# A change to a kernel

A Trainium2 kernel in raw Bass. Each change is traced through the code before it is run; then its result is given, and at the end why.

## The inputs

From the reference program:

~~~python
D_MODEL = 1024
BATCH = 1
SEQ = 512
DEPTH = 2
DEC_BATCH = 8
DEC_SEQ = 1
PAST_LEN = 256
PAGE_SIZE = 128
HEAD_DIM = 64
A_WIDTH = D_MODEL // 2
A_HEADS = A_WIDTH // HEAD_DIM
A_KV_HEADS = A_HEADS // 4
KV_WIDTH = A_KV_HEADS * HEAD_DIM
CMP_BLOCK = 32
CMP_STRIDE = CMP_BLOCK // 2
SEL_BLOCK = 64
SEL_TOP = 16
WINDOW = 512
FORCE_SCORE = 1.0e4
ROT_DIM = HEAD_DIM // 4
ROPE_THETA = 500000.0
B_WIDTH = D_MODEL // 4
CONV_W = 31
C_WIDTH = D_MODEL // 4
C_HEADS = C_WIDTH // HEAD_DIM
LORA_W = 32
LORA_A = 32
LORA_G = 64
RW_SPLITS = (C_WIDTH, C_WIDTH, C_WIDTH, LORA_W, LORA_A, LORA_G)
RW_COLS = sum(RW_SPLITS)
IN_SPLITS = (A_WIDTH,) + (KV_WIDTH,) * 6 + (3 * A_HEADS, B_WIDTH, B_WIDTH, RW_COLS)
IN_COLS = sum(IN_SPLITS)
D_FF = 11 * D_MODEL // 4
RMS_EPS = 1e-6
LN_EPS = 1e-5
GN_EPS = 64e-5
kernel_name = 'nsa_conv_rwkv7_hybrid_step'
~~~

The reference program's inputs, by name, type and shape:

~~~text
x_prompt: float32 [1, 512, 1024]
x_sample: float32 [8, 1, 1024]
cache_cmp_k: float32 [2, 20, 128, 2, 64]
cache_cmp_v: float32 [2, 20, 128, 2, 64]
cache_sel_k: float32 [2, 20, 128, 2, 64]
cache_sel_v: float32 [2, 20, 128, 2, 64]
cache_win_k: float32 [2, 8, 256, 2, 64]
cache_win_v: float32 [2, 8, 256, 2, 64]
state_conv: float32 [2, 8, 30, 256]
state_shift: float32 [2, 8, 896]
state_wkv: float32 [2, 8, 4, 64, 64]
page_table: int32 [8, 2]
w_in: float32 [2, 1024, 2712]
w_out: float32 [2, 1024, 1024]
norms: float32 [2, 6, 1024]
grp_norm: float32 [2, 1024]
ffn_gate: float32 [2, 2, 1024, 2816]
ffn_up: float32 [2, 2, 1024, 2816]
ffn_down: float32 [2, 2, 2816, 1024]
cmp_pe: float32 [2, 2, 32, 64]
cmp_w: float32 [2, 2, 2048, 64]
conv_w: float32 [2, 31, 256]
conv_b: float32 [2, 256]
conv_ln_g: float32 [2, 256]
conv_ln_b: float32 [2, 256]
conv_pw: float32 [2, 256, 256]
conv_pw_b: float32 [2, 256]
rw_mu: float32 [2, 896]
rw_w0: float32 [2, 256]
rw_w2: float32 [2, 32, 256]
rw_a0: float32 [2, 256]
rw_a2: float32 [2, 32, 256]
rw_g2: float32 [2, 64, 256]
rw_kk: float32 [2, 256]
rw_ka: float32 [2, 256]
rw_rk: float32 [2, 4, 64]
rw_ln_w: float32 [2, 256]
rw_ln_b: float32 [2, 256]
~~~

## The kernel

This version passes the check below. Parts that the changes do not touch are left out, as marked.

~~~python
from contextlib import ExitStack
import concourse.bass as bass
from concourse import mybir
import numpy as np
F32 = mybir.dt.float32
F32R = mybir.dt.float32r
I32 = mybir.dt.int32
ALU = mybir.AluOpType
ACT = mybir.ActivationFunctionType
X = mybir.AxisListType.X
P = 128
DEPTH, D, SEQ, DEC = 2, 1024, 512, 8
TOK = SEQ + DEC
# ... lines 14 to 16 left out
FC = DFF // P
HD = 64
NQ, NKV = 8, 2
QT = SEQ // P
# ... lines 21 to 86 left out
UK = 8
U_UP = (0, 100)
U_DN = (44, 144)
U_IN, U_OUT, U_END = 68, 90, 168
# ... lines 91 to 97 stand in the diff
    "pool_stage": ("wc_zero", "qz_ready"),
}
SIGNALS = (
    "act_stage act_step ah_ready akv_mm akv_out bonus_in bonus_mm bonus_used cg_sig cmean cmp_out const_in "
    "conv_in conv_state_out conv_state_t croot csq cvar de_ready decayed dm_ready do_ready dp_ready dpt_out "
    "dpt_ready ds_ready dve_stage dve_step dx_mm f_half f_out fa_out fb_mm fb_out fn_ready fq_ready froot fs_done "
    "gD_in gm_ready gmean gr_ready groot gsq gu_used gvar h_ready hh_out hi_ready hq_ready hroot hs_used kd_out "
    "kd_t kkroot kksq kkss kpage_in lo_ready lora_in lora_mm lora_out lora_w_in mat_mm mats_ready mh_ready "
    "ml_ready nat_full0 nat_full1 nat_full2 nat_full3 nm_ready norms_in o_mm o_out o_used odroot om_ready "
    "osq_ready oss_ready ot_ready p_exp p_used page_in pe_in pool_stage pool_step pt_a pt_d pt_ready pv_ready "
    "pw_in pw_ready qr_ready r_ready r_used recip rest_in rope_in rot_ready rot_used rows_st rw_in s_ready sd_in "
# ... lines 109 to 132 stand in the diff
        self.n = {}
    def up(self, name, k=1):
        self.n[name] = self.n.get(name, 0) + k
        return self.n[name]
    def at(self, name):
        return self.n.get(name, 0)
def trunk(nc, a, o):
    es = ExitStack()
    with es:
# ... lines 142 to 144 left out
        def S(name):
            return sems[name]
        reached = {}
        lay = [0]
        def at(name, n):
            return n + PER[name] * lay[0]
        def stage(name):
            group = next(g for g, names in MILESTONES.items() if name in names)
            return S(group), MILESTONES[group].index(name) + 1 + lay[0] * len(MILESTONES[group])
        def reach(name):
            sem, n = stage(name)
# ... lines 156 to 161 left out
        ps = es.enter_context(nc.psum_tensor("ps", [P, 8, 512], F32))
# ... lines 163 to 181 left out
        big = over("big", at_a, 0, [P, FC * TOK])
        mix = over("mix", at_a, FC * TOK, [P, FC * TOK])
# ... lines 184 to 203 left out
        bones = cst[:, C_BONES:C_BONES + P]
        def halves(v):
            return v.rearrange("p (h n) -> p h n", h=2)
        def pair(b):
            return ps[:, b:b + 2, 0:HALF]
        def chain(eng, name, tally):
            def link(ins):
                ins.then_inc(S(name), 1)
                eng.wait_ge(S(name), at(name, tally.up(name)))
# ... lines 213 to 220 left out
        def mm_tokens(pe, bank, w, x, first, last):
            for h in range(2):
                ins = pe.matmul(ps[:, bank + h, 0:HALF], w, x[:, h * HALF:(h + 1) * HALF], start=first, stop=last)
            return ins
# ... lines 225 to 391 left out
        T_CV, T_CG, T_KC, T_VC, T_GT, T_KS, T_VS, T_KW, T_Q, T_VW, T_RW = 0, 2, 4, 5, 6, 7, 8, 9, 10, 14, 15
        ROW_TILES = (T_KC, T_VC, T_KS, T_VS, T_KW, T_VW)
        NPROJ = 22
# ... lines 395 to 399 left out
        def sp_slot(sp, u, j=None):
# ... lines 401 to 404 left out
        def sp_unit(sp, u, src, nk=UK, j=None):
# ... lines 406 to 420 left out
        def pe_unit(pe, u, bank, xh, xl, k0=0, nk=UK, first=True, last=True, j=None, wait_x=None):
# ... lines 422 to 517 left out
        def dve_out(dve, e, f, link=None):
# ... lines 519 to 677 left out
        def sp_project(sp, T, l):
# ... lines 679 to 682 left out
            for n in range(2):
                sp.dma_start(cst_in[:, n, :], a["state_conv"][L, 4 * n:4 * n + 4]
                             .rearrange("a b j n -> (a b j) n")).then_inc(S("conv_in"), 16)
# ... lines 686 to 689 left out
            sp.dma_start(rope, a["rope"]).then_inc(S("rope_in"), 16)
            for c in range(6, 9):
                sp_win_unit(sp, l, c)
            sp.wait_ge(S("conv_state_t"), at("conv_state_t", 1))
            sp.dma_start(pw, a["conv_pw"][L].rearrange("a (k p) n -> p (a k) n", p=P)).then_inc(S("pw_in"), 16)
            for c in range(9, NPROJ):
                sp_win_unit(sp, l, c)
            sp.wait_ge(S("unit_done"), at("unit_done", U_IN + NPROJ))
            sp.dma_start(shn, a["state_shift"][L].rearrange("a b n -> (a b) n")).then_inc(S("rw_in"), 16)
            for v in range(2):
                for g in range(2):
                    sp.dma_start(peN[:, v, g * HD:(g + 1) * HD], a["cmp_pe"][L, v].rearrange("a j d -> (a j) d"))\
                        .then_inc(S("pe_in"), 16)
            for name, r0, r1 in (("rw_w2", 0, 32), ("rw_a2", 32, 64), ("rw_g2", 64, 128)):
                sp.dma_start(lora[r0:r1, :], a[name][L].rearrange("a r n -> (a r) n")).then_inc(S("lora_w_in"), 16)
            sp_pages(sp, l, ("cmp_v",), (page_v,), "vpage_in")
        def pe_project(pe, T):
            for c in range(4, NPROJ):
                if c == 5:
                    pe_conv_state_in(pe)
                pe.wait_ge(S("p_used"), at("p_used", c - 1 if c >= 6 else c - 3))
                pe_unit(pe, U_IN + c, 2 * (c % 2), xnH, xnL)
                if c == 17:
                    pe_turn(pe, 0, 1)
                elif c == 19:
                    pe_conv_mean(pe, T)
# ... lines 716 to 726 stand in the diff
            for n in range(2):
                for t in range(2):
                    ins = pe.transpose(ps[:, 4, t * 240 + n * 120:t * 240 + n * 120 + 120],
                                       cst_in[:, n, t * P:(t + 1) * P], ident[0:120, 0:120])
            ins.then_inc(S("conv_state_t"), 1)
        def pe_turn(pe, first, last):
            for n in range(first, last):
                b = 6 if n < 2 else 2 * (n % 2)
                if n == 0:
                    pe.wait_ge(S("p_used"), at("p_used", 10))
# ... lines 737 to 744 stand in the diff
                    .then_inc(S("rot_ready"), 1)
        def pe_rows(pe, first, last):
            for i in range(first, last):
                m = P if i < QT else DEC
                b = 4 + 2 * (i % 2)
                if i == 0:
                    pe.wait_ge(S("p_used"), at("p_used", T_VW + 1))
                    pe.wait_ge(S("qr_ready"), at("qr_ready", 2))
                    pe.wait_ge(S("croot"), at("croot", 1))
                if i >= 2:
                    pe.wait_ge(S("r_used"), at("r_used", 2 * (i - 1)))
                for n in range(6):
                    pe.transpose(ps[0:m, b + n // 4, n % 4 * P:(n % 4 + 1) * P], proj[:, ROW_TILES[n], i * P:i * P + m],
                                 ident)
                pe.transpose(ps[0:m, b + 1, 256:256 + 3 * NQ], proj[0:3 * NQ, T_GT, i * P:i * P + m],
                             ident[0:3 * NQ, 0:3 * NQ]).then_inc(S("r_ready"), 1)
        ROT_TILES = (T_KS, T_KW, T_Q, T_Q + 1, T_Q + 2, T_Q + 3)
        def act_project(act, T, link):
            for c in range(2, NPROJ):
                if c + 2 < NPROJ:
                    act_unit(act, U_IN + c + 2)
                if c == 3:
                    act.wait_ge(S("p_used"), at("p_used", 4))
                    act.activation(sg[:, :, :], proj[:, T_CG:T_CG + 2, :], ACT.Sigmoid).then_inc(S("cg_sig"), 1)
# ... lines 769 to 819 left out
                dve.tensor_tensor(dst, dst, rtq[:, n % 2, :], ALU.add).then_inc(S("qr_ready"), 1)
# ... lines 821 to 827 left out
                pool.tensor_tensor(rtq[:, n % 2, :], proj[:, t, :], rope[:, 0, :], ALU.mult).then_inc(S("x_cos"), 1)
        def sp_rows_out(sp, T, l):
            L = slice(l, l + 1)
            names = ("cmp_k", "cmp_v", "sel_k", "sel_v", "win_k", "win_v")
            sp.wait_ge(S("r_used"), at("r_used", 2 * (QT + 1)))
            for n, name in enumerate(names):
                sp.dma_start(o[f"p_{name}"][L].rearrange("a b (i p) g d -> p (a b i) (g d)", p=P),
                             rows[:, 0:QT, n * P:(n + 1) * P]).then_inc(S("rows_st"), 16)
                if n < 4:
                    dst = o[f"s_{name}"][L].rearrange("a b t g d -> (a b t) (g d)")
                else:
                    dst = o[f"s_{name}"][L, :, PAST - 1].rearrange("a b g d -> (a b) (g d)")
                    src = a[f"cache_{name}"][L, :, 1:PAST].rearrange("a b t g d -> (a b) (t g d)")
                    sp.dma_start(o[f"s_{name}"][L, :, 0:PAST - 1].rearrange("a b t g d -> (a b) (t g d)"), src)\
                        .then_inc(S("rows_st"), 16)
                sp.dma_start(dst, rows[0:DEC, QT, n * P:(n + 1) * P]).then_inc(S("rows_st"), 16)
        def dve_conv_in(dve, T, link):
            dve.wait_ge(S("conv_state_t"), at("conv_state_t", 1))
            dve.tensor_copy(uD[:, :, :, 0:CW - 1].rearrange("p t b j -> p (t b) j"),
                            ps[:, 4, 0:480].rearrange("p (x j) -> p x j", j=CW - 1)).then_inc(S("conv_state_out"), 1)
            link(dve.memset(uP[:, :, 0:CW - 1], 0.0))
            dve.wait_ge(S("cg_sig"), at("cg_sig", 1))
            link(dve.tensor_tensor(uP[:, :, CW - 1:CW - 1 + SEQ], proj[:, T_CV:T_CV + 2, 0:SEQ], sg[:, :, 0:SEQ], ALU.mult))
            dve.tensor_tensor(uD[:, :, :, CW - 1], proj[:, T_CV:T_CV + 2, SEQ:TOK], sg[:, :, SEQ:TOK], ALU.mult)\
                .then_inc(S("u_ready"), 1)
            dve.wait_ge(S("u_ready"), at("u_ready", 1))
            dve.wait_ge(S("conv_state_out"), at("conv_state_out", 1))
        def dve_conv_taps(dve, T, first, last):
            for n in range(first, last):
# ... lines 857 to 859 left out
                if j == 0:
                    dve.tensor_scalar(cT[:, t, 0:SEQ], x, w, vec[:, V_CB + t:V_CB + t + 1], ALU.mult, ALU.add)\
                        .then_inc(S("tap"), 1)
                else:
                    dve.wait_ge(S("tap"), at("tap", n - 1))
                    dve.scalar_tensor_tensor(out=cT[:, t, 0:SEQ], in0=x, scalar=w, in1=cT[:, t, 0:SEQ],
                                             op0=ALU.mult, op1=ALU.add).then_inc(S("tap"), 1)
        def dve_conv_end(dve, T, link):
            dve.wait_ge(S("tap"), at("tap", 2 * CW))
            taps = vec[:, V_CW:V_CW + 2 * CW].rearrange("p (j t) -> p t j", t=2).unsqueeze(2)\
                .broadcast_to((P, 2, DEC, CW))
            for t in range(2):
                link(dve.tensor_tensor(dtmp[:, t], uD[:, t], taps[:, t], ALU.mult))
                link(dve.tensor_reduce(cT[:, t, SEQ:TOK], dtmp[:, t], X, ALU.add))
                link(dve.tensor_scalar(cT[:, t, SEQ:TOK], cT[:, t, SEQ:TOK], vec[:, V_CB + t:V_CB + t + 1], None,
                                       ALU.add))
            dve.sem_inc(reach("conv_ready"), 1)
# ... lines 877 to 883 stand in the diff
            for t in range(7):
                pe.transpose(ps[0:DEC + 1, 7 if t < 4 else 0, (t % 4) * P:(t % 4 + 1) * P],
                             proj[:, T_RW + t, SEQ - 1:TOK], ident)
            pe.wait_ge(S("pe_in"), at("pe_in", 64))
            for v in range(2):
                pe.transpose(ps[:, 0, 384 + v * CB:384 + (v + 1) * CB], peN[:, v, :], ident[0:CB, 0:CB])
            pe.wait_ge(S("rw_in"), at("rw_in", 16))
# ... lines 891 to 893 left out
            ins.then_inc(S("state_t"), 1)
        def act_conv_state(act, T, link):
            act.wait_ge(S("state_t"), at("state_t", 1))
# ... lines 897 to 902 left out
            act.sem_inc(reach("state_rows"), 1)
        def sp_state_out(sp, T, l):
            L = slice(l, l + 1)
            sp.wait_ge(*stage("state_rows"))
            for dst, src in ((o["p_conv"][L].rearrange("a b j n -> (a b j) n"), cout[0:CW - 1, 0:256]),
# ... lines 908 to 912 left out
                sp.dma_start(dst, src).then_inc(S("state_st"), 16)
# ... lines 914 to 919 left out
            dve.sem_inc(reach("c_centered"), 1)
# ... lines 921 to 927 left out
            dve.sem_inc(reach("c_scaled"), 1)
        def dve_conv_bias(dve, T, link):
            dve.wait_ge(S("pw_ready"), at("pw_ready", 1))
            for t in range(2):
                ins = dve.tensor_scalar(halves(cT[:, t, :]), pair(4 - 2 * t), vec[:, V_PWB + t:V_PWB + t + 1], None,
                                        ALU.add)
            link(ins)
            dve.sem_inc(reach("ob_ready"), 1)
        def dve_conv_merge(dve, T, link):
            dve.wait_ge(S("croot"), at("croot", 2))
# ... lines 938 to 943 left out
            dve.sem_inc(reach("conv_done"), 1)
        def act_conv_square(act, T, link):
            act.wait_ge(*stage("c_centered"))
            link(act.activation(sg[:, :, :], cT[:, :, :], ACT.Square))
            act.sem_inc(S("csq"), 1)
        def act_conv_root(act, T):
            act.wait_ge(S("cvar"), at("cvar", 1))
            act.activation(halves(cr[:, :]), pair(4), ACT.Sqrt, scale=1 / 256,
                           bias=cst[:, C_EPS + 1:C_EPS + 2]).then_inc(S("croot"), 1)
        def act_conv_silu(act, T, link):
            act.wait_ge(*stage("c_scaled"))
            for t in range(2):
                ins = act.activation(sg[:, t, :], cT[:, t, :], ACT.Silu, bias=vec[:, V_CLB + t:V_CLB + t + 1])
            link(ins)
            act.sem_inc(reach("c_act"), 1)
        def act_conv_sum(act, T, link):
# ... lines 960 to 965 stand in the diff
        def pe_conv_mean(pe, T):
            pe.wait_ge(*stage("conv_ready"))
            pe.wait_ge(S("conv_state_out"), at("conv_state_out", 1))
            for t in range(2):
                ins = mm_tokens(pe, 4, ones, cT[:, t, :], t == 0, t == 1)
            ins.then_inc(S("cmean"), 1)
        def pe_conv_var(pe, T):
            pe.wait_ge(S("csq"), at("csq", 1))
            for t in range(2):
                ins = mm_tokens(pe, 4, ones, sg[:, t, :], t == 0, t == 1)
            ins.then_inc(S("cvar"), 1)
        def pe_conv_pw(pe, T):
            pe.wait_ge(S("pw_in"), at("pw_in", 16))
            pe.wait_ge(*stage("c_act"))
            pe.wait_ge(S("r_used"), at("r_used", 2 * (QT + 1)))
            pe.wait_ge(S("rot_used"), at("rot_used", 6))
            for m in range(2):
                for t in range(2):
                    ins = mm_tokens(pe, 4 - 2 * m, pw[:, t, m * P:(m + 1) * P], sg[:, t, :], t == 0, t == 1)
            ins.then_inc(S("pw_ready"), 1)
        def pe_conv_sum(pe, T):
            pe.wait_ge(S("csq"), at("csq", 2))
            for t in range(2):
                ins = mm_tokens(pe, 2, ones, sg[:, t, :], t == 0, t == 1)
            ins.then_inc(S("cvar"), 1)
# ... lines 991 to 1039 left out
        def pool_compress_zero(pool, T, link):
            pool.wait_ge(S("unit_done"), at("unit_done", U_IN))
            link(pool.memset(big[:, 0:CB * P], 0.0))
            pool.sem_inc(reach("wc_zero"), 1)
        def by_phase(v):
            return v.rearrange("p (n s) -> p s n", s=CS)
        def pool_compress(pool, T, link):
            pool.wait_ge(S("unit_done"), at("unit_done", U_IN + NPROJ))
            for v in range(2):
                if v:
                    pool.wait_ge(S("win_ready"), at("win_ready", v))
                pool.tensor_copy(xc[:, :, 0:SEQ // CS], by_phase(proj[:, T_KC + v, 0:SEQ])).then_inc(S("xc_p"), 1)
                if v == 0:
                    pool.wait_ge(*stage("state_rows"))
                pool.tensor_copy(xc[:, :, XCOLS // CS:NB], by_phase(peT[:, v, :])).then_inc(S("xc_p"), 1)
        XB = (0, 1, 6, 7)
        def pe_compress_t(pe, T, v):
            if v == 0:
                pe.wait_ge(S("kpage_in"), at("kpage_in", DEC * NPAGE * 16))
                pe.wait_ge(*stage("state_rows"))
                pe.wait_ge(S("rot_used"), at("rot_used", 6))
            else:
                pe.wait_ge(S("vpage_in"), at("vpage_in", DEC * NPAGE * 16))
                pe.wait_ge(S("xc_a"), at("xc_a", 1))
                pe.wait_ge(S("xc_d"), at("xc_d", 1))
            for x in range(DEC * NPAGE):
                ins = pe.transpose(ps[:, XB[x // 4], x % 4 * P:(x % 4 + 1) * P], (page_k, page_v)[v][:, x, :], ident)
            ins.then_inc(S("xc_t"), 1)
        def pe_compress(pe, T, v):
            pe.wait_ge(S("wc_in"), at("wc_in", 32 * (v + 1)))
            pe.wait_ge(*stage("ob_ready"))
# ... lines 1071 to 1076 stand in the diff
            ins.then_inc(S("win_ready"), 1)
        def act_compress(act, T, link, v):
            act.wait_ge(S("xc_t"), at("xc_t", v + 1))
            if v:
                act.wait_ge(S("win_ready"), at("win_ready", v))
            for x in range(2):
                ins = act.activation(xc[:, :, 32 * (x + 1):32 * (x + 2)], by_phase(ps[:, x, :]), ACT.Copy)
            ins.then_inc(S("xc_a"), 1)
        def dve_compress_in(dve, T, v):
            dve.wait_ge(S("xc_t"), at("xc_t", v + 1))
            if v:
                dve.wait_ge(S("win_ready"), at("win_ready", v))
            for x in range(2):
                ins = dve.tensor_copy(xc[:, :, 32 * (x + 3):32 * (x + 4)], by_phase(ps[:, 6 + x, :]))
            ins.then_inc(S("xc_d"), 1)
        def dve_compress(dve, T, link, v):
            dve.wait_ge(S("win_ready"), at("win_ready", v + 1))
            link(dve.tensor_copy(cbias[:, v:v + 1], ps[:, 4 + v, NWIN - 1:NWIN]))
            link(dve.tensor_scalar((kcmp, vcmp)[v], ps[:, 4 + v, 0:NWIN], cbias[:, v:v + 1], None, ALU.add))
            dve.sem_inc(S("cmp_out"), 1)
        VB = (4, 5, 0)
        def pe_cmp_rows(pe, T):
            pe.wait_ge(S("cmp_out"), at("cmp_out", 2))
# ... lines 1100 to 1104 left out
            ins.then_inc(S("vc_t"), 1)
        def dve_cmp_rows(dve, T, link):
            dve.wait_ge(S("vc_t"), at("vc_t", 1))
# ... lines 1108 to 1111 left out
            dve.sem_inc(reach("vc_ready"), 1)
            dve.wait_ge(*stage("gates_ready"))
        def act_gates(act, T, link):
            act.wait_ge(S("r_used"), at("r_used", 2 * (QT + 1)))
            act.activation(gates[:, 0:QT, :], rows[:, 0:QT, 768:792], ACT.Sigmoid)
            link(act.activation(gates[0:DEC, QT, :], rows[0:DEC, QT, 768:792], ACT.Sigmoid))
            act.sem_inc(reach("gates_ready"), 1)
# ... lines 1119 to 1129 left out
        def pe_scores(pe, u):
            i, br, _ = UNITS[u]
            nk = keys_of(i, br)[0]
            q, k = (qT, kcmp) if br == CMPB else (qrT, kT[br - 1])
# ... lines 1134 to 1140 stand in the diff
                                start=True, stop=True)
            ins.then_inc(S("s_ready"), 1)
        def pe_prompt(pe, T):
            pe.wait_ge(*stage("vc_ready"))
            pe.wait_ge(S("qr_ready"), at("qr_ready", 6))
            pe_scores(pe, 0)
            pe_scores(pe, 1)
            for u, (i, br, t0) in enumerate(UNITS):
                nk, nt, kk = keys_of(i, br)
                pe.wait_ge(S("p_exp"), at("p_exp", u + 1))
                if u:
                    pe.wait_ge(S("pt_a"), at("pt_a", u))
                    pe.wait_ge(S("pt_d"), at("pt_d", u))
# ... lines 1154 to 1157 left out
                ins.then_inc(S("pt_ready"), 1)
# ... lines 1159 to 1163 left out
        def pe_values(pe, u):
            i, br, t0 = UNITS[u]
            nk, nt, kk = keys_of(i, br)
            pe.wait_ge(S("pt_a"), at("pt_a", u + 1))
            pe.wait_ge(S("pt_d"), at("pt_d", u + 1))
            k = 3 * i + br
            if t0 == 0 and k >= 2:
                pe.wait_ge(S("o_used"), at("o_used", k - 1))
# ... lines 1172 to 1229 left out
        def dve_combine(dve, T, link, k):
# ... lines 1231 to 1240 left out
            dve.tensor_tensor(dst.rearrange("p (h d) -> p h d", d=HD), src, f, ALU.mult).then_inc(S("o_used"), 1)
            dve.wait_ge(S("o_used"), at("o_used", k + 1))
            if br:
                link(dve.tensor_tensor(oacc[:, i, :], oacc[:, i, :], otmp, ALU.add))
        def dve_prompt(dve, T, link):
            dve_softmax(dve, T, link, 0)
            for u, (i, br, _) in enumerate(UNITS):
# ... lines 1248 to 1250 left out
                dve.wait_ge(S("pt_ready"), at("pt_ready", u + 1))
                if u >= 2:
                    dve.wait_ge(S("pv_ready"), at("pv_ready", u - 1))
                dve.tensor_copy(turned(PT[0:kk, u % 2, 1, :], u), turned(ps[0:kk, 5, :], u)).then_inc(S("pt_d"), 1)
# ... lines 1255 to 1258 left out
            for k in range(3 * QT):
                if DONE[k] > len(UNITS) - 2:
                    dve_combine(dve, T, link, k)
            dve.sem_inc(reach("oacc_ready"), 1)
        def dve_prompt_norm(dve, T, link):
            dve.wait_ge(*stage("oroot"))
            link(dve.reciprocal(osq, osq))
            for i in range(QT):
# ... lines 1267 to 1272 stand in the diff
                    .then_inc(S("om_ready"), 1)
            dve.wait_ge(S("om_ready"), at("om_ready", 4))
        def pe_prompt_out(pe, T):
            pe.wait_ge(*stage("on_ready"))
            for t in range(4):
                if t >= 2:
                    pe.wait_ge(S("om_ready"), at("om_ready", t - 1))
                for i in range(QT):
                    heads = oacc[:, i, t * P:(t + 1) * P]
                    ins = pe.transpose(ps[:, t % 2, i * P:(i + 1) * P], heads, ident)
                ins.then_inc(S("ot_ready"), 1)
        def pool_qz(pool, T, link):
            pool.wait_ge(S("win_ready"), at("win_ready", 2))
            pool.wait_ge(S("qr_ready"), at("qr_ready", 6))
# ... lines 1287 to 1292 left out
            pool.sem_inc(reach("qz_ready"), 1)
        def sp_decode_in(sp, T, l):
            def window(kind, dst):
                for n in range(2):
                    sp.dma_start(dst[:, 8 * n:8 * n + 8], a[f"cache_win_{kind}"][slice(l, l + 1), 4 * n:4 * n + 4]
                                 .rearrange("a b (n t) g d -> t (a b n) (g d)", t=P)).then_inc(S("wwin_in"), 16)
            sp.wait_ge(S("xc_t"), at("xc_t", 2))
            sp_pages(sp, l, ("sel_k",), (kpage,), "skpage_in")
            sp.wait_ge(*stage("gates_ready"))
            sp.dma_start(gD, gates[0:DEC, QT, :]).then_inc(S("gD_in"), 16)
            sp.wait_ge(S("pt_ready"), at("pt_ready", len(UNITS)))
# ... lines 1304 to 1401 left out
            act.sem_inc(S("de_ready"), 1)
        def act_decode(act, T, link):
# ... lines 1404 to 1410 left out
            act.wait_ge(*stage("oD_ready"))
            act.activation(oD2, oD, ACT.Square).then_inc(S("osq_ready"), 1)
            act.wait_ge(S("oss_ready"), at("oss_ready", 1))
            act.activation(small[:, 0:DEC], ps[:, 6, 0:DEC], ACT.Sqrt, scale=1 / 512, bias=cst[:, C_EPS:C_EPS + 1])\
                .then_inc(S("odroot"), 1)
        def dve_decode_max(dve, T, link, br):
            dve.wait_ge(S("ds_ready"), at("ds_ready", br + 1))
# ... lines 1418 to 1423 left out
            dve.sem_inc(S("dm_ready"), 1)
        def dve_decode_weigh(dve, T, link, br):
            nk = PAST + DEC if br else NCMP_D
            if br == 0:
                dve.wait_ge(S("gD_in"), at("gD_in", 16))
            dve.wait_ge(S("de_ready"), at("de_ready", br + 1))
# ... lines 1430 to 1432 left out
            dve.sem_inc(S("dp_ready"), 1)
        def dve_decode_turned(dve, T, link, br):
            dve.wait_ge(S("dpt_ready"), at("dpt_ready", br + 1))
            if br:
                dve.tensor_copy(dPT[:, 0:2, :], ps[:, 3, 0:128].rearrange("p (n m) -> p n m", n=2))
                link(dve.tensor_copy(dPT[0:DEC, 2, :], ps[0:DEC, 3, 128:192]))
            else:
# ... lines 1440 to 1446 stand in the diff
            dve_rw_decode(dve, T, link, 0)
            dve_decode_turned(dve, T, link, 0)
            dve_rw_keys(dve, T, link, 9)
# ... lines 1450 to 1465 left out
            dve.wait_ge(S("do_ready"), at("do_ready", 3))
# ... lines 1467 to 1470 left out
            dve.sem_inc(reach("oD_ready"), 1)
            dve.wait_ge(S("odroot"), at("odroot", 1))
# ... lines 1473 to 1478 left out
            dve.sem_inc(reach("attn_done"), 1)
        rw = proj[:, T_RW:NPROJ, :]
        xm = proj[:, 0:7, :]
        wdec, aa, gate, nkk, bb = (big[:, 6144 + 1040 * n:6144 + 1040 * (n + 1)].rearrange("p (m t) -> p m t", m=2)
                                   for n in range(5))
        tt = wks[:, 6656:7696].rearrange("p (m t) -> p m t", m=2)
# ... lines 1485 to 1498 left out
        tok = mix[:, 7 * TOK:7 * TOK + 3072]
        bst, kst, vst_ = (tok[:, 1024 * n:1024 * (n + 1)].rearrange("p (m c n) -> p m c n", m=2, c=NCH)
                          for n in range(3))
        ag = mid[:, 4 * TOK:4 * TOK + 2048].rearrange("p (m c s n) -> p m c s n", m=2, c=NCH, s=2)
        mats = fT[:, 0:4096].rearrange("p (m k c n) -> p m k c n", m=2, k=4, c=NCH)
        inv = proj[:, T_RW:NPROJ, :].rearrange("p c t -> p (c t)")
# ... lines 1505 to 1511 stand in the diff
        sk = wks[:, 8008:8024]
        pend = wks[:, 8024:8040].rearrange("p (m c) -> p m c", m=2)
        i2 = cst[:, C_I2:C_I2 + HD]
        def levels(n):
            return cst[:, C_LVL + n * HD:C_LVL + (n + 1) * HD]
        def bc4(v, n):
            return v.unsqueeze(1).broadcast_to((P, n, v.shape[1]))
        def sp_rwkv(sp, T, l):
            L = slice(l, l + 1)
            sp.wait_ge(S("rows_st"), at("rows_st", 16 * 14))
            sp.wait_ge(S("state_st"), at("state_st", 16 * 5))
            sp.wait_ge(*stage("sd_new"))
            for m in range(2):
                sp.dma_start(o["s_wkv"][L, :, 2 * m:2 * m + 2].rearrange("a b q v k -> (q v) (a b) k"),
                             sd[:, m * DEC:(m + 1) * DEC, :]).then_inc(S("wkv_st"), 16)
            sp.wait_ge(S("mat_mm"), at("mat_mm", 4))
            sp_wout(sp, l, 0, 2)
            for m in range(2):
                sp.wait_ge(S("swk_ready"), at("swk_ready", m + 1))
                sp.dma_start(o["p_wkv"][L, :, 2 * m:2 * m + 2].rearrange("a b q v k -> v (a b q) k"),
                             swk[:, m].rearrange("p (q k) -> p q k", q=2)).then_inc(S("wkv_st"), 16)
# ... lines 1533 to 1539 stand in the diff
                if x >= 2:
                    pe.wait_ge(S("lora_out"), at("lora_out", x - 1))
                for h in range(2):
                    ins = pe.matmul(ps[:, 2 + 4 * (x % 2) + h, 0:HALF], lora[r0:r1, m * P:(m + 1) * P],
                                    xm[r0:r1, 6, h * HALF:(h + 1) * HALF], start=True, stop=True)
                ins.then_inc(S("lora_mm"), 1)
# ... lines 1546 to 1558 stand in the diff
                m = x // 3
                act.wait_ge(S("lora_mm"), at("lora_mm", x + 1))
                dst = halves((wdec, aa, gate)[x % 3][:, m, :])
                src = pair(2 + 4 * (x % 2))
                if x % 3 == 2:
                    act.activation(dst, src, ACT.Copy).then_inc(S("lora_out"), 1)
# ... lines 1565 to 1576 stand in the diff
        def dve_shift(dve, T, link, tiles):
            t = slice(*tiles)
            dve.tensor_tensor(xm[:, t, 1:SEQ], rw[:, t, 0:SEQ - 1], rw[:, t, 1:SEQ], ALU.subtract)
            dve.tensor_scalar(xm[:, t, 0], rw[:, t, 0], -1.0, None, ALU.mult)
            link(dve.tensor_tensor(xm[:, t, SEQ:TOK], shT[:, t], rw[:, t, SEQ:TOK], ALU.subtract))
            for c in range(*tiles):
                ins = dve.scalar_tensor_tensor(out=xm[:, c, :], in0=xm[:, c, :], scalar=vec[:, V_MU + c:V_MU + c + 1],
                                               in1=rw[:, c, :], op0=ALU.mult, op1=ALU.add)
            link(ins)
# ... lines 1586 to 1592 stand in the diff
            link(ins)
            dve.sem_inc(reach("kk_raw"), 1)
        RW_KEY_UNIT, RW_KEY_PARTS = 4, 8
        def dve_rw_keys(dve, T, link, part):
            if part == 0:
                dve.wait_ge(S("lora_out"), at("lora_out", 6))
# ... lines 1599 to 1604 left out
            elif part < 6:
                if part == 2:
                    dve.wait_ge(S("kkroot"), at("kkroot", 2))
# ... lines 1608 to 1612 left out
            elif part == 7:
                link(dve.scalar_tensor_tensor(out=bb, in0=nkk, scalar=-1.0, in1=aa, op0=ALU.mult, op1=ALU.mult))
                dve.wait_ge(*stage("w_ready"))
            elif part < 10:
                m = part - 8
                for c in range(NCH):
                    s = slice(c * CH, (c + 1) * CH)
                    ins = dve.tensor_tensor_scan(pp[:, m, s], wdec[:, m, s], wdec[:, m, s], 1.0, ALU.mult, ALU.bypass)
                link(ins)
                dve.tensor_copy(pend[:, m], pp[:, m, 0:SEQ].rearrange("p (c t) -> p c t", t=CH)[:, :, CH - 1])
            else:
                m, h = (part - 10) // 2, slice(part % 2 * SEQ // 2, (part % 2 + 1) * SEQ // 2)
# ... lines 1625 to 1642 stand in the diff
            if n == 0:
                dve.wait_ge(S("sd_in"), at("sd_in", 32))
                link(dve.tensor_tensor(zt, sd, z, ALU.mult))
                link(dve.tensor_reduce(sk, zt, X, ALU.add))
                dve.wait_ge(*stage("w_ready"))
# ... lines 1648 to 1652 left out
            elif n == 3:
                for m in range(2):
                    ins = dve.tensor_tensor(zt[:, m * DEC:(m + 1) * DEC], z[:, m * DEC:(m + 1) * DEC],
                                            xm[:, 4 + m, SEQ:TOK].unsqueeze(2).broadcast_to((P, DEC, HD)), ALU.mult)
                link(ins)
                link(dve.tensor_tensor(sd, sd, zt, ALU.add))
                dve.sem_inc(reach("sd_new"), 1)
            else:
                link(dve.tensor_tensor(zt, sd, z, ALU.mult))
# ... lines 1662 to 1668 stand in the diff
                def ch(v):
                    return v[:, m, 0:SEQ].rearrange("p (c t) -> p c t", t=CH)
                dve.tensor_tensor(ar[:, m, :, 1, :], ch(xm[:, 0:2, :]), pc[:, m], ALU.mult)
                dve.tensor_tensor(ar[:, m, :, 0, 1:CH], ch(nkk)[:, :, 1:CH], pc[:, m, :, 0:CH - 1], ALU.mult)
                dve.tensor_copy(ar[:, m, :, 0, 0], ch(nkk)[:, :, 0])
                link(dve.tensor_tensor(bt[:, m], ch(bb), ch(tt), ALU.mult))
                link(dve.tensor_tensor(kt[:, m], ch(xm[:, 2:4, :]), ch(tt), ALU.mult))
                e = pend[:, m].unsqueeze(2).broadcast_to((P, NCH, CH))
                link(dve.tensor_tensor(bh[:, m], bt[:, m], e, ALU.mult))
                link(dve.tensor_tensor(kh[:, m], kt[:, m], e, ALU.mult))
                dve.sem_inc(S("decayed"), 1)
# ... lines 1680 to 1682 left out
        def pe_rw_chunks(pe, T):
            for m in range(2):
                pe.wait_ge(S("decayed"), at("decayed", m + 1))
                srcs = (bh[:, m], kh[:, m], xm[:, 4 + m, 0:SEQ].rearrange("p (c t) -> p c t", t=CH), ar[:, m, :, 0, :])
                for n, v in enumerate(srcs):
                    if m:
                        pe.wait_ge(S("stack_out"), at("stack_out", n + 1))
# ... lines 1690 to 1692 left out
                    ins.then_inc(S("stack_t"), 1)
                for n, v in enumerate((bt, kt)):
                    if m:
                        pe.wait_ge(S("mats_ready"), at("mats_ready", n + 1))
# ... lines 1697 to 1831 left out
                        dve.tensor_tensor(xi[:, m], yy[:, m], bc4(i2, NCH), ALU.add).then_inc(S("x_ready"), 1)
# ... lines 1833 to 1842 left out
                    dve.tensor_tensor(xT[:, m], xT[:, m], dxT, ALU.add).then_inc(S("x_ready"), 1)
# ... lines 1844 to 1890 left out
            act.sem_inc(S("gsq"), 1)
# ... lines 1892 to 1897 left out
            act.sem_inc(S("groot"), 1)
# ... lines 1899 to 1905 left out
            act.sem_inc(S("gsq"), 1)
# ... lines 1907 to 2003 left out
                tile(m, 0).then_inc(S("fb_mm"), 1)
            tile(6, 1).then_inc(S("fb_mm"), 1)
            pe_out_sums(pe, e, 0)
            tile(7, 1).then_inc(S("unit_done"), 1)
# ... lines 2008 to 2021 left out
        def act_wout(act, e):
            act_unit(act, U_OUT + 6, KE)
            act_wout_early(act, 3)
            act.wait_ge(*stage("merged_ready"))
# ... lines 2026 to 2029 left out
            for m in range(full(e)):
# ... lines 2031 to 2035 left out
                act.activation(sq[:, m % 2, :], f_v[:, m, :], ACT.Square).then_inc(S("fq_ready"), 1)
            act_end(act, e)
        def dve_wout(dve, e):
# ... lines 2039 to 2047 left out
                    dve_unit(dve, U_UP[1] + 1)
            dve_add_square(dve, e, full(e) - 1)
            for h in range(2):
                for m in (6, 7):
# ... lines 2052 to 2060 stand in the diff
            sp_wout(sp, l, 2, KC + 2)
        def pe_mixer(pe, T):
# ... lines 2063 to 2074 stand in the diff
            pe_rw_out(pe, T)
        def act_mixer(act, T, link):
            act_project(act, T, link)
            act_conv_state(act, T, link)
# ... lines 2079 to 2084 stand in the diff
            act_prompt(act, T, link)
            act_decode(act, T, link)
            act_rw_chunks(act, T, link)
            act_rw_out(act, T, link)
# ... lines 2089 to 2105 stand in the diff
            dve_decode(dve, T, link)
            dve_rw_decay(dve, T, link)
            dve_rw_chunks(dve, T, link)
            dve_rw_out(dve, T, link)
        def pool_mixer(pool, T, l, link):
            pool_compress_zero(pool, T, link)
# ... lines 2112 to 2117 stand in the diff
            sp_first(sp)
            for l in layers(T):
                sp_ffn(sp, l, 0)
                sp_mixer(sp, T, l)
# ... lines 2122 to 2200 left out
~~~

## The check

Each version is built for the chip and then run in the instruction-level simulator with its race detector on. The run must end, and the outputs must be finite and agree with the reference within bounds. A version can fail by a data race, a semaphore race, a deadlock, NaN or inf, wrong values, a read of memory that it has not written, or a refusal by the build. The simulator fills memory that was never written with NaN and refuses most reads of bytes that still belong to an earlier tile.

## Change 1, to the kernel above

~~~diff
--- before.py
+++ after.py
@@ -91,7 +91,7 @@
 KE = 6
 DN_K = ((0, 8), (8, 8), (16, 6))
 MILESTONES = {
-    "dve_stage": ("conv_ready", "c_centered", "c_scaled", "ob_ready", "lora_in", "conv_done", "kk_raw",
+    "dve_stage": ("conv_ready", "c_centered", "c_scaled", "ob_ready", "lora_in", "kk_raw", "conv_done",
                   "vc_ready", "oacc_ready", "on_ready", "sd_new", "oD_ready", "attn_done",
                   "bonus_in", "g_centered", "oc_ready", "merged_ready"),
     "act_stage": ("c_act", "state_rows", "lora_act", "gates_ready", "w_ready", "oroot"),
@@ -109,24 +109,24 @@
     "sg_ready skpage_in sq_added st_mm st_ready stack_out stack_t state_st state_t svpage_in swk_ready swk_t tap "
     "trans_mm u_ready unit_done ur_ready vc_t vec_in vec_t vn_ready vn_t vpage_in wc_in win_ready wkv_st wu_mm "
     "wu_out wu_out_d wwin_in x_cos x_dec_out x_in x_ready x_rows_out x_t xc_a xc_d xc_p xc_t xh_ready xl_ready "
-    "y_masked y_mm y_out y_st y_t z_ready zb_ready "
+    "y_masked y_mm y_out y_st y_t z_ready z_used zb_ready "
 ).split()
 PER = {
     "act_step": 18, "akv_mm": 2, "akv_out": 2, "bonus_mm": 1, "bonus_used": 1, "cg_sig": 1, "cmean": 1, "cmp_out": 2,
     "conv_in": 32, "conv_state_out": 1, "conv_state_t": 1, "croot": 2, "csq": 2, "cvar": 2, "de_ready": 3,
     "decayed": 2, "dm_ready": 3, "do_ready": 3, "dp_ready": 3, "dpt_out": 3, "dpt_ready": 3, "ds_ready": 3,
-    "dve_step": 226, "dx_mm": 10, "fa_out": 8, "fb_mm": 8, "gD_in": 16, "gmean": 1, "groot": 2, "gsq": 2, "gvar": 2,
+    "dve_step": 221, "dx_mm": 10, "fa_out": 8, "fb_mm": 8, "gD_in": 16, "gmean": 1, "groot": 2, "gsq": 2, "gvar": 2,
     "hh_out": 2, "kd_out": 8, "kd_t": 8, "kkroot": 2, "kksq": 2, "kkss": 2, "kpage_in": 256, "lora_mm": 6,
     "lora_out": 6, "lora_w_in": 48, "mat_mm": 4, "mats_ready": 4, "mh_ready": 8, "ml_ready": 8, "nm_ready": 26,
     "o_mm": 2, "o_out": 2, "o_used": 12, "odroot": 1, "om_ready": 4, "osq_ready": 1, "oss_ready": 1, "ot_ready": 4,
-    "p_exp": 26, "p_used": 22, "pe_in": 64, "pool_step": 6, "pt_a": 26, "pt_d": 26, "pt_ready": 26, "pv_ready": 26,
+    "p_exp": 26, "p_used": 22, "pe_in": 64, "pool_step": 11, "pt_a": 26, "pt_d": 26, "pt_ready": 26, "pv_ready": 26,
     "pw_in": 16, "pw_ready": 1, "qr_ready": 6, "r_ready": 5, "r_used": 10, "rope_in": 16, "rot_ready": 6,
     "rot_used": 6, "rows_st": 224, "rw_in": 16, "s_ready": 26, "sd_in": 32, "skpage_in": 256, "st_mm": 14,
     "st_ready": 16, "stack_out": 8, "stack_t": 8, "state_st": 80, "state_t": 1, "svpage_in": 256, "swk_ready": 2,
     "swk_t": 2, "tap": 62, "trans_mm": 2, "u_ready": 1, "unit_done": 168, "vc_t": 1, "vec_in": 256, "vec_t": 1,
     "vpage_in": 256, "wc_in": 64, "win_ready": 2, "wkv_st": 64, "wu_mm": 2, "wu_out": 1, "wu_out_d": 1, "wwin_in": 64,
     "x_cos": 6, "x_ready": 12, "xc_a": 2, "xc_d": 2, "xc_p": 4, "xc_t": 2, "y_masked": 12, "y_mm": 12, "z_ready": 5,
-    "zb_ready": 5,
+    "z_used": 4, "zb_ready": 5,
 }
 class Tally:
     def __init__(self):
@@ -716,11 +716,16 @@
                     pe_turn(pe, 1, 2)
                 elif c == 20:
                     pe_conv_var(pe, T)
-            pe_rows(pe, 0, QT + 1)
+            pe_turn(pe, 2, 3)
+            pe_rows(pe, 0, 2)
+            pe_turn(pe, 3, 4)
+            pe_rows(pe, 2, 4)
+            pe_turn(pe, 4, 5)
+            pe_rows(pe, 4, QT + 1)
+            pe_turn(pe, 5, 6)
             pe_conv_state(pe, T)
-            pe_turn(pe, 2, 6)
+            pe_conv_pw(pe, T)
             pe_compress_t(pe, T, 0)
-            pe_conv_pw(pe, T)
         def pe_conv_state_in(pe):
             pe.wait_ge(S("conv_in"), at("conv_in", 32))
             pe.wait_ge(S("p_used"), at("p_used", 3))
@@ -737,8 +742,9 @@
                 if n == 1:
                     pe.wait_ge(S("rot_used"), at("rot_used", 1))
                 if n == 2:
+                    pe.wait_ge(S("p_used"), at("p_used", NPROJ - 1))
+                if n == 3:
                     pe.wait_ge(S("p_used"), at("p_used", NPROJ))
-                    pe.wait_ge(*stage("state_rows"))
                 if n >= 4:
                     pe.wait_ge(S("rot_used"), at("rot_used", n - 1))
                 mm_tokens(pe, b, cst[:, C_ROT:C_ROT + P], proj[:, ROT_TILES[n], :], True, True)\
@@ -877,7 +883,7 @@
         def pe_conv_state(pe, T):
             pe.wait_ge(S("u_ready"), at("u_ready", 1))
             pe.wait_ge(S("r_used"), at("r_used", 2 * (QT + 1)))
-            pe.wait_ge(S("p_used"), at("p_used", NPROJ))
+            pe.wait_ge(S("rot_used"), at("rot_used", 5))
             for t in range(2):
                 pe.transpose(ps[0:CW - 1, 6, t * P:(t + 1) * P], uP[:, t, SEQ:SEQ + CW - 1], ident)
                 ins = pe.transpose(ps[0:DEC, 6, 256 + t * P:256 + (t + 1) * P], uD[:, t, :, CW - 1], ident)
@@ -960,6 +966,7 @@
             act.wait_ge(*stage("ob_ready"))
             link(act.activation(sg[:, :, :], cT[:, :, :], ACT.Square))
             act.sem_inc(S("csq"), 1)
+        def act_conv_sum_root(act, T, link):
             act.wait_ge(S("cvar"), at("cvar", 2))
             act.activation(halves(cr[:, :]), pair(2), ACT.Sqrt, scale=1 / 256,
                            bias=cst[:, C_EPS:C_EPS + 1]).then_inc(S("croot"), 1)
@@ -1071,6 +1078,8 @@
             pe.wait_ge(S("xc_p"), at("xc_p", 2 * (v + 1)))
             pe.wait_ge(S("xc_a"), at("xc_a", v + 1))
             pe.wait_ge(S("xc_d"), at("xc_d", v + 1))
+            if v:
+                pe.wait_ge(S("kkroot"), at("kkroot", 1))
             for j in range(CB):
                 ins = pe.matmul(ps[:, 4 + v, 0:NWIN], wc[:, j, :], xc[:, j % CS, j // CS:j // CS + NWIN],
                                 start=j == 0, stop=j == CB - 1)
@@ -1134,7 +1143,7 @@
             if u >= 2:
                 pe.wait_ge(S("p_exp"), at("p_exp", u - 1))
             if u == 1:
-                pe.wait_ge(S("kkroot"), at("kkroot", 2))
+                pe.wait_ge(S("lora_out"), at("lora_out", 6))
             for t, g, c in heads_of(u):
                 h = slice(g * HD, (g + 1) * HD)
                 ins = pe.matmul(ps[:, 2 * (u % 2) + g, c:c + nk], q[h, t, i * P:(i + 1) * P], k[h, 0:nk],
@@ -1267,6 +1276,7 @@
                 link(dve.tensor_scalar(oacc[:, i, :], oacc[:, i, :], osq[:, i:i + 1], None, ALU.mult))
             dve.sem_inc(reach("on_ready"), 1)
         def dve_prompt_out(dve, T, link):
+            dve.wait_ge(S("state_st"), at("state_st", 5 * 16))
             for t in range(4):
                 dve.wait_ge(S("ot_ready"), at("ot_ready", t + 1))
                 dve.tensor_scalar(merged[:, t, 0:SEQ], ps[:, t % 2, :], vec[:, V_GRP + t:V_GRP + t + 1], None, ALU.mult)\
@@ -1440,7 +1450,6 @@
                 link(dve.tensor_copy(dPT[0:NCMP_D, 0, :], ps[0:NCMP_D, 3, 0:64]))
             dve.sem_inc(S("dpt_out"), 1)
         def dve_decode(dve, T, link):
-            dve_rw_spread(dve, T, link, 0)
             dve_decode_max(dve, T, link, 0)
             dve_rw_keys(dve, T, link, 8)
             dve_decode_weigh(dve, T, link, 0)
@@ -1505,7 +1514,8 @@
         xi, xT, yy = (inv[:, 1024 * n:1024 * (n + 1)].rearrange("p (m c n) -> p m c n", m=2, c=NCH) for n in range(3))
         oT = mid[:, 0:2 * TOK].rearrange("p (m t) -> p m t", m=2)
         sd = mid[:, 2 * TOK:2 * TOK + 1024].rearrange("p (x k) -> p x k", k=HD)
-        zz = big[:, 2048:3072].rearrange("p (x k) -> p x k", k=HD)
+        zz = [v.rearrange("p (x k) -> p x k", k=HD)
+              for v in (big[:, 2048:3072], mix[:, T_RW * TOK + 2048:T_RW * TOK + 3072])]
         zt = big[:, 3072:4096].rearrange("p (x k) -> p x k", k=HD)
         shn = wks[0:DEC, 6656:6656 + RWC]
         shT = wks[:, 7952:8008].rearrange("p (c b) -> p c b", c=7)
@@ -1533,7 +1543,7 @@
         def pe_lora(pe, T, first, last):
             pe.wait_ge(S("lora_w_in"), at("lora_w_in", 3 * 16))
             pe.wait_ge(*stage("lora_act"))
-            pe.wait_ge(S("croot"), at("croot", 2))
+            pe.wait_ge(S("kkroot"), at("kkroot", 2))
             pe.wait_ge(S("xc_d"), at("xc_d", 2))
             for x in range(first, last):
                 m, (r0, r1) = x // 3, ((0, 32), (32, 64), (64, 128))[x % 3]
@@ -1546,13 +1556,24 @@
         def pe_kk_norm(pe, T):
             for m in range(2):
                 pe.wait_ge(S("kksq"), at("kksq", m + 1))
-                pe.wait_ge(S("lora_out"), at("lora_out", 5 + m))
-                mm_tokens(pe, 2 + 4 * m, bones, tt[:, m, :], True, True).then_inc(S("kkss"), 1)
+                if m == 0:
+                    pe.wait_ge(S("cmp_out"), at("cmp_out", 1))
+                else:
+                    pe.wait_ge(S("croot"), at("croot", 2))
+                mm_tokens(pe, 4 - 2 * m, bones, tt[:, m, :], True, True).then_inc(S("kkss"), 1)
         def act_lora_in(act, T, link):
             act.wait_ge(*stage("lora_in"))
             act.activation(xm[0:32, 6, :], xm[0:32, 6, :], ACT.Tanh)
             link(act.activation(xm[64:128, 6, :], xm[64:128, 6, :], ACT.Sigmoid))
             act.sem_inc(reach("lora_act"), 1)
+        def act_kk_square(act, T, link):
+            act.wait_ge(*stage("kk_raw"))
+            for m in range(2):
+                act.activation(tt[:, m, :], nkk[:, m, :], ACT.Square).then_inc(S("kksq"), 1)
+        def act_kk_root(act, T, link):
+            for m in range(2):
+                act.wait_ge(S("kkss"), at("kkss", m + 1))
+                act.activation(halves(tt[:, m, :]), pair(4 - 2 * m), ACT.Sqrt).then_inc(S("kkroot"), 1)
         def act_lora(act, T, link):
             act.wait_ge(*stage("conv_done"))
             for x in range(6):
@@ -1565,12 +1586,6 @@
                 else:
                     bias = (V_W0, V_A0)[x % 3] + m
                     act.activation(dst, src, ACT.Sigmoid, bias=vec[:, bias:bias + 1]).then_inc(S("lora_out"), 1)
-            act.wait_ge(*stage("kk_raw"))
-            for m in range(2):
-                act.activation(tt[:, m, :], nkk[:, m, :], ACT.Square).then_inc(S("kksq"), 1)
-            for m in range(2):
-                act.wait_ge(S("kkss"), at("kkss", m + 1))
-                act.activation(halves(tt[:, m, :]), pair(2 + 4 * m), ACT.Sqrt).then_inc(S("kkroot"), 1)
             act.wait_ge(S("lora_out"), at("lora_out", 6))
             link(act.activation(wdec, wdec, ACT.Exp, scale=-float(np.exp(-0.5))))
             act.sem_inc(reach("w_ready"), 1)
@@ -1586,7 +1601,6 @@
         def dve_shift_state(dve, T, link):
             dve.wait_ge(*stage("state_rows"))
         def dve_kk(dve, T, link):
-            dve.wait_ge(S("state_st"), at("state_st", 5 * 16))
             for m in range(2):
                 ins = dve.tensor_scalar(nkk[:, m, :], xm[:, 2 + m, :], vec[:, V_KK + m:V_KK + m + 1], -1.0,
                                         ALU.mult, ALU.mult)
@@ -1625,18 +1639,28 @@
                 link(dve.reciprocal(tt[:, m, h], pp[:, m, h]))
         def pe_rw_decode(pe, T, n):
             pe.wait_ge(S("z_ready"), at("z_ready", n + 1))
+            if n:
+                pe.wait_ge(S("z_used"), at("z_used", n))
+            else:
+                pe.wait_ge(*stage("oacc_ready"))
+            z = zz[n % 2]
             for h in range(2):
-                ins = pe.matmul(ps[:, 4 + h, :], bones, zz[:, 8 * h:8 * h + 8, :].rearrange("p x k -> p (x k)"),
+                ins = pe.matmul(ps[:, 4 + h, :], bones, z[:, 8 * h:8 * h + 8, :].rearrange("p x k -> p (x k)"),
                                 start=True, stop=True)
             ins.then_inc(S("zb_ready"), 1)
-        def dve_rw_spread(dve, T, link, n):
-            v = (nkk, wdec, bb, xm[:, 2:4, :], xm[:, 0:2, :])[n][:, :, SEQ:TOK]
-            for m in range(2):
-                ins = dve.tensor_tensor(zz[:, m * DEC:(m + 1) * DEC, :],
-                                        v[:, m].unsqueeze(2).broadcast_to((P, DEC, HD)),
-                                        i2.unsqueeze(1).broadcast_to((P, DEC, HD)), ALU.mult)
-            link(ins)
-            dve.sem_inc(S("z_ready"), 1)
+        def pool_rw_spread(pool, T, link):
+            pool.wait_ge(*stage("oacc_ready"))
+            pool.wait_ge(*stage("w_ready"))
+            for n, x in enumerate((nkk, wdec, bb, xm[:, 2:4, :], xm[:, 0:2, :])):
+                v = x[:, :, SEQ:TOK]
+                if n >= 2:
+                    pool.wait_ge(S("zb_ready"), at("zb_ready", n - 1))
+                for m in range(2):
+                    ins = pool.tensor_tensor(zz[n % 2][:, m * DEC:(m + 1) * DEC, :],
+                                             v[:, m].unsqueeze(2).broadcast_to((P, DEC, HD)),
+                                             i2.unsqueeze(1).broadcast_to((P, DEC, HD)), ALU.mult)
+                link(ins)
+                pool.sem_inc(S("z_ready"), 1)
         def dve_rw_decode(dve, T, link, n):
             dve.wait_ge(S("zb_ready"), at("zb_ready", n + 1))
             z = ps[:, 4:6, :].rearrange("p h (x k) -> p (h x) k", k=HD)
@@ -1662,7 +1686,7 @@
                 for m in range(2):
                     link(dve.tensor_reduce(oT[:, m, SEQ:TOK], zt[:, m * DEC:(m + 1) * DEC], X, ALU.add))
             if n < 4:
-                dve_rw_spread(dve, T, link, n + 1)
+                dve.sem_inc(S("z_used"), 1)
         def dve_rw_decay(dve, T, link):
             pc = pp[:, :, 0:SEQ].rearrange("p m (c t) -> p m c t", t=CH)
             for m in range(2):
@@ -2052,9 +2076,9 @@
                     dve_wout_add(dve, e, m, h)
         def sp_mixer(sp, T, l):
             sp_project(sp, T, l)
-            sp_rows_out(sp, T, l)
             sp_compress_w(sp, T, l, 1)
             sp_state_out(sp, T, l)
+            sp_rows_out(sp, T, l)
             sp_decode_in(sp, T, l)
             sp_rwkv(sp, T, l)
             sp.wait_ge(S("o_mm"), at("o_mm", 2))
@@ -2063,12 +2087,12 @@
             pe_project(pe, T)
             pe_compress(pe, T, 0)
             pe_conv_sum(pe, T)
+            pe_kk_norm(pe, T)
             pe_compress_t(pe, T, 1)
             pe_lora(pe, T, 0, 2)
             pe_compress(pe, T, 1)
             pe_lora(pe, T, 2, 6)
             pe_cmp_rows(pe, T)
-            pe_kk_norm(pe, T)
             pe_prompt(pe, T)
             pe_decode(pe, T)
             pe_rw_chunks(pe, T)
@@ -2079,6 +2103,9 @@
             act_compress(act, T, link, 0)
             act_conv_sum(act, T, link)
             act_lora_in(act, T, link)
+            act_kk_square(act, T, link)
+            act_conv_sum_root(act, T, link)
+            act_kk_root(act, T, link)
             act_compress(act, T, link, 1)
             act_gates(act, T, link)
             act_lora(act, T, link)
@@ -2089,17 +2116,17 @@
         def dve_mixer(dve, T, link):
             dve_project(dve, T, link)
             dve_shift_state(dve, T, link)
+            dve_conv_bias(dve, T, link)
             dve_compress_in(dve, T, 0)
-            dve_conv_bias(dve, T, link)
             dve_shift(dve, T, link, (6, 7))
             dve.sem_inc(reach("lora_in"), 1)
             dve_shift(dve, T, link, (0, 4))
+            dve_kk(dve, T, link)
             dve_compress(dve, T, link, 0)
+            dve.wait_ge(S("xc_p"), at("xc_p", 4))
+            dve_shift(dve, T, link, (4, 6))
             dve_compress_in(dve, T, 1)
             dve_conv_merge(dve, T, link)
-            dve_kk(dve, T, link)
-            dve.wait_ge(S("xc_p"), at("xc_p", 4))
-            dve_shift(dve, T, link, (4, 6))
             dve_compress(dve, T, link, 1)
             dve_cmp_rows(dve, T, link)
             dve_prompt(dve, T, link)
@@ -2112,6 +2139,7 @@
             pool_rope(pool, T, link)
             pool_compress(pool, T, link)
             pool_qz(pool, T, link)
+            pool_rw_spread(pool, T, link)
         @block.sync
         def _(sp):
             T = Tally()
~~~

### Trace

1. The hunks, in order.
- MILESTONES: `kk_raw` goes before `conv_done`. PER: `dve_step` 226 to 221, `pool_step` 6 to 11, new `z_used` 4.
- `pe_project`: turns 2 to 5 interleave with rows; `pe_conv_pw` precedes `pe_compress_t(0)`.
- `pe_turn`: n=2 waits `p_used` 21, n=3 waits 22; `state_rows` goes.
- `pe_conv_state`: `p_used` 22 becomes `rot_used` 5.
- `act_conv_sum` is split.
- `pe_compress`: v=1 adds `kkroot` 1. `pe_scores` u=1: `kkroot` 2 becomes `lora_out` 6.
- The `state_st` wait moves from `dve_kk` to `dve_prompt_out`.
- `zz` becomes two buffers; spreading moves to Pool.
- `pe_lora` waits `kkroot` 2; `pe_kk_norm` uses banks 4,5 then 2,3; ACT kk work leaves `act_lora`.
- The SP, PE, ACT, DVE and Pool mixer orders change.

2. Do milestone numbers follow the DVE queue? `dve_conv_bias` reaches `ob_ready`, then `lora_in`, then `dve_kk` reaches `kk_raw`, then `dve_conv_merge` reaches `conv_done`, then `vc_ready`. That is the new tuple. ACT's tuple is untouched and its order is still `state_rows`, `lora_act`, `gates_ready`, `w_ready`.

3. Counts. Five `link(ins)` leave DVE (226-5=221) and five enter Pool (6+5=11). `z_used` is raised for n=0..3, four times. `z_ready` and `zb_ready` stay 5. The kk links and increments move without changing number.

4. Turn banks. `b = 6 if n < 2 else 2 * (n % 2)` gives 0,2,0,2 for n=2..5. Projection c=20 used banks 0,1, and `p_used` 21 drains it. c=21 used 2,3, and 22 drains it. n=4 waits `rot_used` 3 (turn 2 drained); n=5 waits 4. Rows use 4,5 and 6,7, disjoint from these.

5. Can the interleaving hang? Row 4 now stands behind turn 4, which needs `rot_used` 3. If DVE drained every row before rope tile 2, there would be a cycle. `r_used` counts two per row in waits such as `2 * (i - 1)`; shared between two engines those waits would be ambiguous, so one engine raises it. The draining lines are left out, so which engine is not shown. With ACT draining rows and DVE the ropes, PE reaches turn 4 after rows 0 to 3, and DVE needs only turn 2 and Pool's `x_cos`; no cycle is shown.

6. `pe_conv_state` writes banks 6, 7 and 0. `r_used` 10 frees 6 and 7; `rot_used` 5 frees bank 0 after turn 4. It reads `proj` tiles 15 to 21; the removed `p_used` 22 was already waited for at turn 3 on the same queue. Next, `pe_conv_pw` writes 4,5 and 2,3 behind `r_used` 10 and `rot_used` 6. `pe_compress_t(0)` writes 0,1,6,7 behind `state_rows` and `rot_used` 6. All are closed.

7. DVE runs bias before compress-in: `pw_ready` now precedes `xc_t` 1 on PE, so the swap agrees. `pe_compress(0)` writes bank 4 after `ob_ready`, which followed the bias read of 4,5 and 2,3.

8. kk chain. DVE reaches `kk_raw` before waiting for `win_ready` 1. ACT: `csq` 2, lora-in, squares (`kksq` 1, 2), then root on `cvar` 2 giving `croot` 2, then the kk roots. PE: conv_sum into 2,3 gives `cvar` 2; norm m=0 waits `kksq` 1 and `cmp_out` 1, so DVE's read of bank 4 is over; m=1 waits `croot` 2, so ACT's read of 2,3 is over. ACT's root into `tt[:, m]` waits `kkss` m+1. No cycle appears.

9. After that, PE does compress_t(1) on 0,1,6,7, then `pe_lora(0,2)` on 2,3 and 6,7 behind `kkroot` 2 and `xc_d` 2. DVE reaches `xc_d` 2 after `cmp_out` 1 and `xc_p` 4; Pool needs only `win_ready` 1 for that. `pe_compress(1)` writes bank 5 after `kkroot` 1, which drained 4,5. `pe_scores` u=1 uses 2,3: the last kk reader precedes lora, and `lora_out` 6 drains lora.

10. `dve_shift(4, 6)` overwrites `proj` tiles 4 and 5, which Pool copies into `xc`; the `xc_p` 4 wait moved with it. Tiles 0 to 3 are shifted before that as in the old order.

11. Pool spread. Sources: `nkk`, `bb` and the keys `xm[:, 2:4]` are finished in the key parts before 8. Whether all eight run before `oacc_ready` sits in left-out lines, but `dve_decode` starts after `dve_prompt` and old spread 0 stood at its head. `wdec` is covered by `w_ready`. Operands are all SBUF, and the Trainium skill's GPSIMD page bars only PSUM. Writes: n=2 to `zz[0]` waits `zb_ready` 1, n=3 to `zz[1]` waits 2, n=4 waits 3: each names the last reader.

12. `zz[1]` is `mix[9848:10872]`, the bytes of `yy` (T_RW offset 7800 plus 2048). The shifted `rw` tiles there were last read before `oacc_ready`. `yy` is written in DVE's chunks, after `dve_rw_decode` has waited for `zb_ready` 5.

13. `pe_rw_decode` n=0 adds `oacc_ready`, closing DVE's and the prompt's use of banks 4,5. n=1 waits `z_used` 1. For n=0 and n=3 the read of `z` stands in a `link` before the increment; n=1 and 2 are partly left out.

14. Removed `state_st` wait: does `cout` share bytes with `nkk` or `tt`? Old `act_lora` wrote `wdec`, `aa` and `gate` with no such wait, so those are clear. The wait now stands before the writes of `merged` tiles 0 to 3 in `dve_prompt_out`, the place an overlap with them would need. `cout`'s address is left out. `tt` does share `shn`, but `state_rows` follows PE's read of it.

15. Earlier writes of `nkk` (`big[9264:10304]`) and `tt` now precede PE's read of `page_v`, whose address is left out. Nothing printed puts them together. The SP reorder puts `state_out` after `compress_w(1)` as before, and `rows_out` needs only `r_used`.

16. Weighed: printed semaphores and banks close. The riskiest new access is `nkk` and `tt` written without the `state_st` wait; the nearest closing line is the wait now ahead of `merged` tiles 0 to 3. A hidden overlap would be a data race, and row draining on DVE a hang. The forecast is a pass.

Verdict before the run: it passes the check (chance of passing: 68 in 100).

### Result

The version passed the check. It also gave the right result on a Trainium2 chip.

## Why change 1 passed

A near version failed with a data race:

~~~text
PsumBankConflict: PSUM bank conflict (core 0): PE WRITE(ps) and the earlier DVE READ(ps) both use PSUM bank 0, partitions 0-31, and nothing orders them: the earlier instruction is DVE instruction #375 and engine PE is only synchronized with DVE instructions through #373.
Prior Instruction I-19271 : DVE TensorTensor wait:S[x_cos]>=5 out=[dt.float32@mid_52_set+1040:[[4160, 128], [1, 520]]] in=[dt.float32@ps_set:[[4096, 128], [512, 2], [1, 260]], dt.float32@big_62_set+10484:[[11440, 128], [1, 520]]] op=AluOpType.mult  update:S[rot_used]++1
[cut]
~~~

From that version to this one (the hunks that bear on the fault; 3 others are left out):

~~~diff
--- before.py
+++ after.py
@@ -869,5 +884,5 @@
             pe.wait_ge(S("u_ready"), at("u_ready", 1))
             pe.wait_ge(S("r_used"), at("r_used", 2 * (QT + 1)))
-            pe.wait_ge(S("p_used"), at("p_used", NPROJ))
+            pe.wait_ge(S("rot_used"), at("rot_used", 5))
             for t in range(2):
                 pe.transpose(ps[0:CW - 1, 6, t * P:(t + 1) * P], uP[:, t, SEQ:SEQ + CW - 1], ident)
~~~

The riskiest place is PSUM bank 0 between the last rope turns and `pe_conv_state`. Turns n=2 and n=4 use bank 0. Turn 5 waits only `rot_used` 4, which covers turn 3. Then `ps[0:DEC + 1, 7 if t < 4 else 0, ...]` writes bank 0, partitions 0 to 8, for t=4 to 6. The line that keeps it right is `pe.wait_ge(S("rot_used"), at("rot_used", 5))`, which follows DVE's read of turn 4.

The near version had `p_used` at `NPROJ` there, which turn 3 had already waited for. Its message names a DVE read waiting `x_cos` 5 and raising `rot_used`, which is rope tile n=4. PE was ordered only through #373, likely tile n=3. The PE write is not named by line; likely the t=4 transpose.

The rule comes from the message, and the Trainium skill's PSUM page agrees: two engines on one bank and quadrant need an order.

The kernel before change 1 waited `kkroot` 2 at score unit 1. In the new order PE has passed that before the matmuls of `pe_lora`, whose x=4 output uses banks 2 and 3, so keeping that wait would likely leave a second race. The passing version waits `lora_out` 6.

The trace in hindsight. The forecast was right. Step 6 decided it: "`rot_used` 5 frees bank 0 after turn 4" is the order the near version lacked. Step 9 closed banks 2 and 3 with `lora_out` 6.



Step 5 guessed which engine drains rows and which the ropes; the message shows DVE raising `rot_used`, while the row drain stays unprinted. Steps 11, 13, 14 and 15 rested partly on left-out lines: the key parts, decode n=1 and 2, the address of `cout`, and that of `page_v`. Step 12 also assumed where `proj` starts. The pass shows no fault from these in the simulator's run, and the chip gave the right result.

To carry over. When PE work is interleaved so that a PSUM bank is reused sooner, check that the wait before the new write counts the last reader of that bank, not an earlier user whose semaphore was already met.
